# A change to a kernel

A Trainium2 kernel in Tile. Each change is traced through the code before it is run; then its result is given, and at the end why.

## The inputs

From the reference program:

~~~python
D_MODEL = 1024
BATCH = 1
SEQ = 512
DEPTH = 2
MEM_LEN = 256
HEAD_DIM = 64
N_SB_HEADS = 8
N_FOX_HEADS = 8
N_MEM_HEADS = 4
MEM_HEAD_DIM = 128
SB_W = N_SB_HEADS * HEAD_DIM
FOX_W = N_FOX_HEADS * HEAD_DIM
MEM_W = N_MEM_HEADS * MEM_HEAD_DIM
N_BRANCH = 3
IN_W = 3 * SB_W + 3 * FOX_W + N_FOX_HEADS + MEM_W
D_FF = ((8 * D_MODEL // 3 + 127) // 128) * 128
Q_BLOCK = 128
RMS_EPS = 1e-6
kernel_name = 'hybrid_sb_fox_mem_macaron'
_drawn_inputs = setup_inputs
def setup_inputs(seed: int = 0) -> dict:
    key = jax.random.key(seed)
    ks = jax.random.split(key, 32)
    L = DEPTH
    def w(k, shape, fan_in):
        return jax.random.normal(k, shape, jnp.float32) * (fan_in ** -0.5)
    def gain(k, shape):
        return 1.0 + 0.05 * jax.random.normal(k, shape, jnp.float32)
    return {
        'x': jax.random.normal(ks[0], (BATCH, SEQ, D_MODEL), jnp.float32),
        'mem': jax.random.normal(ks[1], (BATCH, MEM_LEN, D_MODEL), jnp.float32),
        'ffn1_pre_g': gain(ks[2], (L, D_MODEL)),
        'ffn1_post_g': gain(ks[3], (L, D_MODEL)),
        'ffn1_w_gate': w(ks[4], (L, D_MODEL, D_FF), D_MODEL),
        'ffn1_w_up': w(ks[5], (L, D_MODEL, D_FF), D_MODEL),
        'ffn1_w_down': w(ks[6], (L, D_FF, D_MODEL), D_FF),
        'mix_pre_g': gain(ks[7], (L, D_MODEL)),
        'mix_post_g': gain(ks[8], (L, D_MODEL)),
        'w_in': w(ks[9], (L, D_MODEL, IN_W), D_MODEL),
        'b_forget': 2.0 + 0.5 * jax.random.normal(ks[10], (L, N_FOX_HEADS), jnp.float32),
        'mem_norm_g': gain(ks[11], (D_MODEL,)),
        'w_mem_kv': w(ks[12], (L, D_MODEL, 2 * MEM_W), D_MODEL),
        'w_gate': w(ks[13], (L, D_MODEL, N_BRANCH * D_MODEL), D_MODEL),
        'b_gate': 0.02 * jax.random.normal(ks[14], (L, N_BRANCH * D_MODEL), jnp.float32),
        'w_br_sb': w(ks[15], (L, SB_W, D_MODEL), SB_W),
        'w_br_fox': w(ks[16], (L, FOX_W, D_MODEL), FOX_W),
        'w_br_mem': w(ks[17], (L, MEM_W, D_MODEL), MEM_W),
        'w_out': w(ks[18], (L, D_MODEL, D_MODEL), D_MODEL),
        'ffn2_pre_g': gain(ks[19], (L, D_MODEL)),
        'ffn2_post_g': gain(ks[20], (L, D_MODEL)),
        'ffn2_w_gate': w(ks[21], (L, D_MODEL, D_FF), D_MODEL),
        'ffn2_w_up': w(ks[22], (L, D_MODEL, D_FF), D_MODEL),
        'ffn2_w_down': w(ks[23], (L, D_FF, D_MODEL), D_FF),
    }
def setup_inputs(seed=0):
    import zlib
    import numpy as np
    out = dict(_drawn_inputs(seed))
    spreads = {}
    factors = {'mem_norm_g': 5.854, 'b_gate': 7.169}
    for name, (base, spread) in spreads.items():
        noise = np.random.default_rng([zlib.crc32(name.encode()), seed]).standard_normal(out[name].shape)
        drawn = base * np.exp(spread * noise) if base else spread * noise
        out[name] = __import__('jax').numpy.asarray(drawn.astype(out[name].dtype))
    for name, factor in factors.items():
        out[name] = (out[name] * factor).astype(out[name].dtype)
    return out
~~~

## The kernel

This version passes the check below. Parts that the changes do not touch are left out, as marked.

~~~python
import math
from contextlib import ExitStack
import concourse.bass as bass
import concourse.tile as tile
from concourse import mybir
from concourse.masks import make_identity
from concourse._compat import with_exitstack
F32 = mybir.dt.float32
F32R = mybir.dt.float32r
BF16 = mybir.dt.bfloat16
AF = mybir.ActivationFunctionType
ALU = mybir.AluOpType
AX = mybir.AxisListType
PSUM = bass.MemoryType.PSUM
P = 128
EPS = 1e-6
@with_exitstack
def kernel_body(
    ctx: ExitStack,
    tc: tile.TileContext,
    x: bass.AP,
    mem: bass.AP,
# ... lines 23 to 45 left out
):
    nc = tc.nc
    _, S, D = x.shape
    M = mem.shape[1]
    L = w_in.shape[0]
    NT = S // P
    ND = D // P
    MT = M // P
    HD = 64
    NP = 4
    NH = 8
    HEAD_ROWS = ((slice(0, HD), slice(HD, P), 0), (slice(HD, P), slice(0, HD), 1))
    NMH = 4
    NF = 22
    FC = 8
    NC = 2
    QF = 4
    TRI = (0, 512, 896, 1152)
    TRIW = 1280
    QLO = (0, 128, 256, 256)
    cst = ctx.enter_context(tc.tile_pool(name="cst", bufs=1))
    sb = ctx.enter_context(tc.tile_pool(name="sb", bufs=1))
    ps = ctx.enter_context(tc.tile_pool(name="ps", bufs=1, space=PSUM))
    nc.scalar.preload_act_table_set("natural_log_exp_and_others")
    ident = cst.tile([P, P], F32, name="ident")
    make_identity(nc, ident)
    ident16 = cst.tile([P, P], BF16, name="ident16")
    eps_t = cst.tile([P, 1], F32, name="eps_t")
    nc.vector.memset(eps_t[:], D * EPS)
    one_t = cst.tile([P, 1], F32, name="one_t")
    nc.vector.memset(one_t[:], 1.0)
    masks16 = cst.tile([P, P + 1], BF16, name="masks16")
    causal16, strict16 = masks16[:, 0:P], masks16[:, 1:P + 1]
    sel = cst.tile([104, NH], F32, name="sel")
    def tmp(name):
        return sb.tile([P, S], F32, tag="f32t", bufs=5, name=name)
    BUFS = {"u": 2, "v": 6, "q": 2, "k": 2, "o": 8, "tri": 2, "raw": 2, "rs": 1, "cs": 1, "wh": 4, "wl": 4, "f": 4}
    def stile(shape, tag, name, dt=F32R):
        return sb.tile(shape, dt, tag=tag, bufs=BUFS[tag], name=name)
    def blk(tag, name):
        return stile([P, 2, S], tag, name)
    def pbank(tag, name):
        return ps.tile([P, S], F32, tag=tag, bufs=4, name=name)
    gain_srcs = (ffn1_pre_g, ffn1_post_g, mix_pre_g, mix_post_g, ffn2_pre_g, ffn2_post_g)
    memg = cst.tile([P, ND], F32, name="memg")
    nbgate = cst.tile([P, L, 3 * ND], F32, name="nbgate")
    bfor = cst.tile([NH, L], F32, name="bfor")
    def vectors():
        vecs, n = tmp("vecs"), L * 3 * ND
        nc.gpsimd.dma_start(vecs[0:ND, 0:P], mem_norm_g.rearrange("(d p) -> d p", p=P))
        nc.gpsimd.dma_start(vecs[0:n, P:2 * P], b_gate.rearrange("l (d p) -> (l d) p", p=P))
        yield 0.0
        pt = pbank("z", "vecs_t")
        nc.tensor.transpose(pt[:, 0:ND], vecs[0:ND, 0:P], ident[0:ND, 0:ND])
        nc.tensor.transpose(pt[:, P:P + n], vecs[0:n, P:2 * P], ident[0:n, 0:n])
        nc.scalar.copy(memg[:], pt[:, 0:ND])
        nc.scalar.mul(nbgate[:].rearrange("p l d -> p (l d)"), pt[:, P:P + n], -1.0)
        yield 0.2
    def gain_row(i, l, tag, name):
        t = stile([P, D], tag, name, F32)
        nc.sync.dma_start(t[:], gain_srcs[i][l:l + 1, :].broadcast_to([P, D]))
        return t
# ... lines 108 to 121 left out
    HALVES = (slice(0, S // 2), slice(S // 2, S))
    FULL = slice(0, S)
    def split(h_ap, l_ap, src, scale=None):
        if scale is None:
            nc.scalar.copy(h_ap, src)
            nc.vector.tensor_tensor(l_ap, src, h_ap.bitcast(F32), ALU.subtract)
        else:
            nc.scalar.activation(h_ap, src, AF.Copy, scale=scale)
            nc.vector.scalar_tensor_tensor(l_ap, src, scale, h_ap.bitcast(F32), ALU.mult, ALU.subtract)
    def log1p_exp(t, z, bias=0.0):
        nc.scalar.activation(t, z, AF.Exp, bias=bias)
        nc.vector.tensor_scalar(t, t, 2.0 ** 62, None, ALU.min)
        nc.scalar.activation(t, t, AF.Ln, bias=one_t[:t.shape[0]])
    def sigmoid_neg(t, z, bias):
        log1p_exp(t, z, bias=bias)
        nc.vector.scalar_tensor_tensor(t, z, bias, t, ALU.add, ALU.max)
        nc.scalar.activation(t, t, AF.Exp, scale=-1.0)
    def mm3(pt, lh, ll, rh, rl, start, stop, free=False):
        nc.tensor.matmul(pt, lh, rh, start=start, stop=False, skip_group_check=free)
        nc.tensor.matmul(pt, lh, rl, start=False, stop=False, skip_group_check=free)
        nc.tensor.matmul(pt, ll, rh, start=False, stop=stop, skip_group_check=free)
    def gemm(pt, units, m, act, ks=None):
        last = sum(un.nk for un in units) - 1
        for un in units:
            for k in range(un.nk):
                kk = un.k0 + k
                if ks is not None and kk not in ks:
                    continue
                c = slice(m * P, (m + 1) * P)
                ah, al = act(kk)
                mm3(pt, un.h[:, k, c], un.l[:, k, c], ah, al, kk == 0, kk == last)
                yield 3 * pt.shape[1] * PE_US
    def quad_act(ts):
        return lambda k, c=FULL: (ts[k // 4][:, k % 4, 0, c], ts[k // 4][:, k % 4, 1, c])
    def list_act(ts):
        return lambda k, c=FULL: (ts[k][:, 0, c], ts[k][:, 1, c])
    PE_US = 1 / 2370.0
    class Unit:
        def __init__(self, src, k0, nk, c0, ncol, name, scale=None):
            self.tags = ("wh", "wl")
            self.src, self.k0, self.nk, self.c0, self.ncol, self.name, self.scale = src, k0, nk, c0, ncol, name, scale
            self.h = self.raw = None
        def waits(self):
            return self.raw is None and self.h is None
        def need(self):
            return 1
        def fetch(self):
            if not self.waits():
                return
            Q.fetched += 1
            self.raw = stile([P, self.nk, self.ncol], "raw", "raw_" + self.name, F32)
            nc.sync.dma_start(self.raw[:], self.src[self.k0 * P:(self.k0 + self.nk) * P, self.c0:self.c0 + self.ncol]
                              .rearrange("(k p) c -> p k c", p=P))
        def load(self):
            if self.h is not None:
                return
            self.fetch()
            self.split_from(self.raw[:])
            self.raw = None
            Q.fetched -= 1
            Q.fetch_ahead()
        def split_from(self, raw):
            shape = [P, self.nk, self.ncol]
            if isinstance(self.tags, str):
                both = stile([P, 2] + shape[1:], self.tags, "w_" + self.name)
                self.h, self.l = both[:, 0], both[:, 1]
            else:
                self.h = stile(shape, self.tags[0], "wh_" + self.name)[:]
                self.l = stile(shape, self.tags[1], "wl_" + self.name)[:]
            split(self.h, self.l, raw, scale=self.scale)
    class BlockUnit(Unit):
        BLOCKS = ((0, 0), (1, 0), (0, 0), (1, 1), (1, 1), (1, 1), (1, 0))
        def __init__(self, n, src, rows, k0, nk, ncol, keep, name):
            super().__init__(src, k0, nk, 0, ncol, name)
            self.n, self.rows, self.keep, self.fetched = n, rows, keep, False
        def waits(self):
            return not self.fetched
        def need(self):
            return 2 if self.n == 5 else 1
        def block(self, dst, b):
            r = (b[0] * self.rows + self.k0) * P
            nc.sync.dma_start(dst, self.src[r:r + self.nk * P, b[1] * self.ncol:(b[1] + 1) * self.ncol]
                              .rearrange("(k p) c -> p k c", p=P))
        def fetch(self):
            if self.fetched:
                return
            self.fetched = True
            Q.fetched += self.need()
            if self.n == 2:
                self.block(self.keep.get(self.k0), (0, 1))
            self.raw, self.raw2 = (stile([P, self.nk, self.ncol], "raw", f"raw{i}_" + self.name, F32)
                                   if i < self.need() else None for i in range(2))
            self.block(self.raw[:], self.BLOCKS[self.n])
            if self.raw2 is not None:
                self.block(self.raw2[:], (0, 1))
        def load(self):
            if self.h is not None:
                return
            self.fetch()
            src = r = self.raw[:]
            if self.n in (2, 3, 6):
                src = t = self.keep.get(self.k0)
                a, b = (r, t) if self.n == 3 else (t, r)
                nc.vector.tensor_tensor(t, a, b, ALU.subtract)
            elif self.n == 5:
                nc.vector.tensor_tensor(r, r, self.raw2[:], ALU.subtract)
            self.split_from(src)
            self.raw = None
            Q.fetched -= self.need()
            Q.fetch_ahead()
    class SumUnit(Unit):
        RING = ((0, 0), (0, 1), (1, 1), (0, 0), (0, 1), (1, 0), (1, 1))
        def __init__(self, n, src, c0, keep, name):
            super().__init__(src, 0, ND // 2, c0, QF // 2 * P, name, -1.0 if n == 6 else None)
            self.n, self.keep = n, keep
        def block(self, dst, b, k, nk):
            r, c = (b[1] * self.nk + k) * P, self.c0 + b[0] * self.ncol
            nc.sync.dma_start(dst, self.src[r:r + nk * P, c:c + self.ncol].rearrange("(k p) c -> p k c", p=P))
        def fetch(self):
            if not self.waits():
                return
            Q.fetched += 1
            if self.n in (2, 5):
                self.keep[self.n] = stile([P, self.nk, self.ncol], "o", "s_" + self.name, F32)
                self.block(self.keep[self.n][:], (1, 0) if self.n == 2 else (0, 0), 0, self.nk)
            self.raw = stile([P, self.nk, self.ncol], "raw", "raw_" + self.name, F32)
            self.block(self.raw[:], self.RING[self.n], 0, self.nk)
        def load(self):
            if self.h is not None:
                return
            self.fetch()
            src = r = self.raw[:]
            if self.n in (2, 3, 4, 5):
                src = t = self.keep[5 if self.n == 5 else 2][:]
                a, b, op = {2: (t, r, ALU.add), 3: (t, r, ALU.subtract), 4: (r, t, ALU.subtract),
                            5: (t, r, ALU.subtract)}[self.n]
                nc.vector.tensor_tensor(t, a, b, op)
            self.split_from(src)
            self.raw = None
            Q.fetched -= 1
            Q.fetch_ahead()
    class Keep:
        def __init__(self, make):
            self.make, self.got = make, {}
        def get(self, *key):
            if key not in self.got:
                self.got[key] = self.make(*key)
            return self.got[key]
    def wpair(src, ktiles, c0, name, scale=None):
        return [Unit(src, k, min(4, ktiles - k), c0, 256, f"{name}_{k}", scale) for k in range(0, ktiles, 4)]
    class Queue:
        AHEAD = 4
        def __init__(self):
            self.jobs, self.at, self.gen, self.hold = [], 0, None, False
            self.chains, self.t = [], 0.0
            self.fetched = 0
        def add(self, units, run, ready=None):
            self.jobs.append((units, run, ready))
            return len(self.jobs)
        def step(self, limit):
            while True:
                if self.gen is None:
                    if self.at >= limit:
                        return None
                    units, run, ready = self.jobs[self.at]
                    if ready is not None and not ready():
                        return None
                    for un in units:
                        un.load()
                    if not self.hold:
                        self.load_ahead()
                    self.gen = run()
                for us_ in self.gen:
                    return us_
                self.gen = None
                self.at += 1
        def load_ahead(self, n=AHEAD):
            ahead, i = 0, self.at + 1
            while i < len(self.jobs) and ahead < n:
                for un in self.jobs[i][0]:
                    un.load()
                    ahead += 1
                i += 1
            self.hold = False
        def load_next(self, n):
            for units, _, _ in self.jobs[self.at + 1:]:
                for un in units:
                    if un.h is None:
                        if n == 0:
                            return
                        un.load()
                        n -= 1
        def fetch_ahead(self):
            for units, _, _ in self.jobs[self.at:]:
                for un in units:
                    if un.waits():
                        if self.fetched + un.need() > BUFS["raw"]:
                            return
                        un.fetch()
        def until(self, n):
            while self.step(n) is not None:
                pass
        def spawn(self, chain):
            self.chains.append([self.t, chain])
        def weave(self, chain, limit, must=0):
            self.chains, self.t = [], 0.0
            if chain is not None:
                self.spawn(chain)
            while self.chains or self.at < must:
                c = min(self.chains, key=lambda c: c[0]) if self.chains else None
                if c is not None and c[0] <= self.t:
                    kind, us_ = next(c[1], (None, 0.0))
                    if kind is None:
                        self.chains.remove(c)
                    elif kind == "pe":
                        self.t += us_
                    else:
                        c[0] = self.t + us_
                    continue
                dt = self.step(limit)
                if dt is not None:
                    self.t += dt
                else:
                    assert self.chains or self.at >= must
                    self.t = max([self.t] + [min(c[0] for c in self.chains)] if self.chains else [self.t])
    Q = Queue()
    hT = []
    hsave = nc.dram_tensor("hsave", (NT, P, D), F32, kind="Internal").ap()
    HF = (slice(0, S), slice(S, D))
    def load_h(t, src=None):
        nc.sync.dma_start(hT[t][:], hsave[t] if src is None else src[t * P:(t + 1) * P, :])
    def new_h(name):
        hT[:] = [stile([P, D], "o", f"h{name}_{t}", F32) for t in range(NT)]
    assert D == 32 * 32
    RS = -16.0
    def rstd(st, a, b=None):
        s, m, y, w = st[:, a:a + 1], st[:, 3:4], st[:, 4:5], st[:, 5:6]
        if b is None:
            nc.scalar.activation(y, s, AF.Ln, bias=eps_t[:])
            nc.vector.tensor_scalar(m, s, D * EPS, None, ALU.add)
        else:
            nc.vector.tensor_scalar(m, s, st[:, b:b + 1], D * EPS, ALU.add, ALU.add)
            nc.scalar.activation(y, m, AF.Ln)
        nc.scalar.activation(y, y, AF.Exp, scale=-0.5)
        nc.vector.scalar_tensor_tensor(w, m, y, y, ALU.mult, ALU.mult)
        nc.vector.scalar_tensor_tensor(y, w, -3.0, y, ALU.add, ALU.mult)
        return y
    class Sub:
        def __init__(self, name, g_post, g_pre, half, tag):
            self.name, self.g_post, self.g_pre, self.half, self.tag = name, g_post, g_pre, half, tag
            self.done, self.us = set(), []
        def ready(self, tiles):
            return lambda: self.done.issuperset(tiles)
        def begin(self):
            self.fs = [stile([P, D], "f", f"f{self.name}_{t}", F32) for t in range(NT)]
        def gains(self):
            if self.g_post is not None:
                self.gp = gain_row(*self.g_post, self.tag, "gp" + self.name)
            if self.g_pre is not None:
                self.gq = gain_row(*self.g_pre, self.tag, "gq" + self.name)
            self.sf, self.sh = ([sb.tile([P, 6], F32, tag="ns" + x, bufs=NT, name=f"n{x}{self.name}_{t}")
                                 for t in range(NT)] for x in "fh")
        def squared(self, src, st, a, junk):
            nc.scalar.activation(junk, src, AF.Square, accum_out=st[:, a:a + 1])
        def scaled(self, dst, src, hf):
            c = RS * (0.5 if self.half else 1.0)
            nc.vector.scalar_tensor_tensor(dst, src, c, self.gp[:, HF[hf]], ALU.mult, ALU.mult)
        def alloc(self):
            if not self.us:
                self.us = [stile([P, 4, 2, S], "u", f"us_{self.name}_{i}") for i in range(2)]
        def result(self, t, hf, src):
            sq = tmp(f"sq{self.name}_{t}_{hf}")
            self.squared(src, self.sf[t], hf, sq[:])
            self.scaled(self.fs[t][:, HF[hf]], src, hf)
        def residual(self, t):
            r = rstd(self.sf[t], 0, 1)
            f, h = self.fs[t], hT[t]
            if self.g_pre is None:
                for c in HF:
                    nc.vector.scalar_tensor_tensor(h[:, c], f[:, c], r, h[:, c], ALU.mult, ALU.add)
                    nc.sync.dma_start(out[0, t * P:(t + 1) * P, c], h[:, c])
            else:
                nc.vector.scalar_tensor_tensor(h[:], f[:], r, h[:], ALU.mult, ALU.add)
                self.squared(h[:], self.sh[t], 0, f[:])
        def normed(self, t, save=True):
            r = rstd(self.sh[t], 0)
            nc.vector.scalar_tensor_tensor(self.fs[t][:], hT[t][:], r, self.gq[:], ALU.mult, ALU.mult)
            if save:
                nc.sync.dma_start(hsave[t], hT[t][:])
        def turned(self, t):
            self.alloc()
            ts_ = slice(t * P, (t + 1) * P)
            for hf in range(2):
                pt = pbank("z", f"ut{self.name}_{t}_{hf}")
                for e in range(4):
                    d = 4 * hf + e
                    nc.tensor.transpose(pt[:, e * P:(e + 1) * P], self.fs[t][:, d * P:(d + 1) * P], ident[:])
                split(self.us[hf][:, :, 0, ts_], self.us[hf][:, :, 1, ts_],
                      pt[:].rearrange("p (e q) -> p e q", e=4), scale=RS)
            self.done.add(t)
        def chain(self, t):
            self.residual(t)
            if self.g_pre is not None:
                yield ("wait", W_H)
                self.normed(t)
                yield ("wait", W_U + W_T * t)
                self.turned(t)
                yield ("pe", 0.9)
    W_H, W_U, W_T = 4.8, 4.2, 1.5
    def ffn(l, src, wg, wu, wd, dst, name, spare, aside=None):
# ... lines 432 to 435 left out
        def hidden(f, pg, pu):
            s = tmp(f"s{name}_{f}")
            nc.scalar.activation(s[:], pg[:], AF.Silu)
            if f < NC * FC:
                i = 2 * f // FC
                if f % (FC // 2) == 0:
                    hr[i] = stile([P, FC // 2, S], ("k", "tri")[f // FC], f"hr{name}_{i}", F32)
                nc.vector.tensor_tensor(hr[i][:, f % (FC // 2)], pu[:], s[:], ALU.mult)
                return
            nc.vector.tensor_tensor(s[:], pu[:], s[:], ALU.mult)
            hid[f] = blk(tags[f - NC * FC], f"hid{name}_{f}")
            split(hid[f][:, 0], hid[f][:, 1], s[:])
            if f == NF - 1:
                tc.keep_in_program_order(nc.scalar.preload_act_table_set("natural_log_exp_and_others"))
        def halved(f, ug, uu, half):
            if half == 0:
                st["p"] = [pbank("mm", f"p{x}{name}_{f + m}") for x in "gu" for m in range(2)]
            c = HALVES[half]
            for i, pt in enumerate(st["p"]):
                yield from gemm(pt[:, c], (ug, uu)[i // 2], i % 2, lambda k: act(k, c))
            Q.hold = False
            if half == 1:
                for m in range(2):
                    hidden(f + m, st["p"][m], st["p"][2 + m])
        def gates(f, ug):
            st[f] = [pbank("mm", f"pg{name}_{f + m}") for m in range(2)]
            for m in range(2):
                yield from gemm(st[f][m][:], ug, m, act)
        def ups(f, uu):
            for m in range(2):
                pu = pbank("mm", f"pu{name}_{f + m}")
                yield from gemm(pu[:], uu, m, act)
                hidden(f + m, st[f][m], pu)
        def down_out(t, hf, pt):
            f = dst.fs[t][:, HF[hf]]
            if hf == 0:
                nc.vector.tensor_tensor(f, f, pt[:], ALU.add)
                return f
            s = tmp(f"f{name}_{t}")
            nc.vector.tensor_tensor(s[:], f, pt[:], ALU.add)
            return s[:]
        def sums():
            places = (("o", "o"), ("o", "o"), ("q", "q"), ("v", "rs"))
            ts = [[stile([P, ND // 2, S // 2], g, f"t{name}_{i}_{x}") for x, g in enumerate(p)]
                  for i, p in enumerate(places)]
            st["t"] = ts
            tt, sub = nc.vector.tensor_tensor, ALU.subtract
            for k in range(0, ND // 2, 2):
                ks = slice(k, k + 2)
                b = lambda i, j, part: src.us[i][:, ks, part, HALVES[j]].bitcast(F32)
                b01, t, w = (sb.tile([P, 2, S // 2], F32, tag="f32t", bufs=5, name=f"{x}{name}_{k}") for x in ("b01", "t", "w"))
                out = lambda i, v: split(ts[i][0][:, ks], ts[i][1][:, ks], v)
                tt(b01[:], b(0, 1, 0), b(0, 1, 1), ALU.add)
                tt(t[:], b01[:], b(0, 0, 0), sub)
# ... lines 490 to 500 left out
        def quad(f, up, n, un):
            key = ("m", f, up, SUM[n])
            if n in (0, 1, 2):
                st[key] = pbank("mm", f"p{'gu'[up]}{name}_{f}_{n}")[:].rearrange("p (m q) -> p m q", m=2)
                if f % QF == 0 and n == 0 and not up:
                    hr[f // QF] = stile([P, QF, S], ("k", "tri")[f // FC], f"hr{name}_{f // QF}", F32)
            pt = st[key]
            if n in (0, 1, 4):
                i, j = ((0, 0), (1, 0), None, None, (1, 1))[n]
                bh, bl = (src.us[i][:, :, part, HALVES[j]] for part in range(2))
            else:
                bh, bl = st["t"][{2: 0, 3: 1, 5: 2, 6: 3}[n]]
            opens, ends = n in (0, 1, 2), n in (1, 4, 6)
            for k in range(ND // 2):
                for m in range(2):
                    c = slice(m * P, (m + 1) * P)
                    mm3(pt[:, m], un.h[:, k, c], un.l[:, k, c], bh[:, k], bl[:, k], opens and k == 0 and m == 0,
                        ends and k == ND // 2 - 1, free=True)
                    yield 3 * S // 2 * PE_US
            i, j = QTO[n]
            r = hr[f // QF][:, 2 * i:2 * i + 2, HALVES[j]]
            add, mult = ALU.add, ALU.mult
            if up and n in (0, 2, 3):
                st["c", f, i, j] = tmp(f"c{name}_{f}_{n}")[:].rearrange("p (m q) -> p m q", m=2)
            c = st.get(("c", f, i, j)) if up else r
            if n in (0, 2, 3):
                nc.scalar.copy(c, pt)
                return
            if n == 6:
                c = pt
            else:
                nc.vector.tensor_tensor(c, c, pt, add)
            if up:
                nc.vector.tensor_tensor(r, r, c, mult)
            else:
                nc.scalar.activation(r, c, AF.Silu)
        QTO = ((0, 0), (0, 0), (1, 1), (0, 1), (0, 1), (1, 1), (1, 0))
        def first_factor(ci, n):
            a = lambda i, j: hr[2 * ci + j][:, :, HALVES[i]]
            nm = f"{name}_{ci}_{n}"
            h, l = (stile([P, FC // 2, S // 2], "v", f"a{x}{nm}")[:] for x in "hl")
            if n == 2:
                st["s", ci] = stile([P, FC // 2, S // 2], "v", f"as{nm}", F32)[:]
            s = st.get(("s", ci))
            if n == 2:
                nc.vector.tensor_tensor(s, a(1, 0), a(1, 1), ALU.add)
            elif n == 3:
                nc.vector.tensor_tensor(s, s, a(0, 0), ALU.subtract)
            elif n == 4:
                nc.vector.tensor_tensor(s, a(0, 1), s, ALU.subtract)
            elif n == 5:
                nc.vector.tensor_tensor(s, a(0, 0), a(1, 0), ALU.subtract)
            src = (a(0, 0), a(0, 1), s, s, s, s, a(1, 1))[n]
            split(h, l, src, scale=-1.0 if n == 6 else None)
            st["a", ci, n] = h, l
        SUM = (0, 1, 2, 0, 2, 0, 0)
        TO = ((0, 0), (0, 0), (1, 1), (0, 1), (0, 1), (1, 1), (1, 0))
        def product(ci, n, uns):
            if n == 0 and ci == 0:
                dst.begin()
            if n < 6:
                first_factor(ci, n + 1)
            elif ci + 1 < NC:
                first_factor(ci + 1, 0)
            if n in (0, 1, 2):
                st["b", SUM[n]] = [pbank("z", f"pd{name}_{ci}_{n}_{e}") for e in range(2)]
            pts = st["b", SUM[n]]
            h, l = st["a", ci, n]
            opens, ends = n in (0, 1, 2), n in (1, 4, 6)
            for un in uns:
                for k in range(un.nk):
                    kk = un.k0 + k
                    for e in range(2):
                        c = slice(e * P, (e + 1) * P)
                        mm3(pts[e][:], h[:, kk, c], l[:, kk, c], un.h[:, k], un.l[:, k], opens and kk == 0,
                            ends and kk == FC // 2 - 1, free=True)
                        yield 3 * S * PE_US
            i, hf = TO[n]
            for e in range(2):
                f = dst.fs[2 * i + e][:, HF[hf]]
                if ci == 0 and n in (0, 2, 3, 6):
                    nc.scalar.copy(f, pts[e][:])
                else:
                    nc.vector.tensor_tensor(f, f, pts[e][:], ALU.add)
        def products(ci):
            def make(k0):
                if ci == 0:
                    return stile([P, 2, S], "o", f"bt{name}_{k0}", F32)[:]
                if k0 == 0:
                    st["bt"] = stile([P, 2, 2, S], "k", f"bt{name}", F32)
                return st["bt"][:, k0 // 2]
            keep, w = Keep(make), wd[l, ci * FC * P:(ci + 1) * FC * P]
            for n in range(7):
                uns = [BlockUnit(n, w, FC // 2, k, 2, S, keep, f"d{name}_{ci}_{n}_{k}") for k in range(0, FC // 2, 2)]
                yield uns, (lambda n=n, uns=uns: product(ci, n, uns))
        marks = {}
        def plain(f):
            ug = wpair(wg[l], ND, f * P, f"g{name}_{f}")
            uu = wpair(wu[l], ND, f * P, f"u{name}_{f}")
            return ug, uu, (ug, lambda: gates(f, ug)), (uu, lambda: ups(f, uu))
        ug, uu, _, _ = plain(0)
        marks["early"] = ug + uu
        for un, place in zip(ug + uu, ("tri", "tri", (spare, spare), (spare, spare))):
            un.tags = place
        Q.add(ug + uu, lambda: halved(0, ug, uu, 0), src.ready((0, 1)))
        Q.add([], lambda: halved(0, ug, uu, 1), src.ready(range(NT)))
        marks["first"] = len(Q.jobs)
        Q.add([], sums)
        for job in plain(2)[2:]:
            Q.add(*job)
        if name == "a0":
            Q.add([], vectors)
        ORDER = [(0, n) for n in range(6)] + [(1, 0), (0, 6)] + [(1, n) for n in range(1, 6)] + [None, (1, 6)]
        def quads(f):
            keeps = {}, {}
            for one in ORDER:
                if one is None:
                    yield None
                    continue
                up, n = one
                un = SumUnit(n, (wg, wu)[up][l], f * P, keeps[up], f"{'gu'[up]}{name}_{f}_{n}")
                yield [un], lambda up=up, n=n, un=un: quad(f, up, n, un)
        down0, down1 = products(0), products(1)
        mid = [job for f in (8, 10) for job in plain(f)[2:]]
        for at, job in enumerate(quads(4)):
            if at == 10:
                Q.add([], lambda: iter(first_factor(0, 0) or ()))
            Q.add(*(job or mid.pop(0)))
        Q.add(*next(down0))
        for job in mid:
            Q.add(*job)
            Q.add(*next(down0))
        for at, job in enumerate(quads(12)):
            if at in (4, 9):
                Q.add(*next(down0))
            Q.add(*(job or next(down0)))
        assert next(down0, None) is None
        Q.add(*next(down1))
        def reload(t):
            if t == 0:
                new_h("r" + name)
            load_h(t, x[0] if name == "a0" else None)
            return iter(())
        for i, f in enumerate(range(NC * FC, NF, 2)):
            for e, job in enumerate(plain(f)[2:]):
                if 2 * i + e < NT:
                    Q.add([], lambda t=2 * i + e: reload(t))
                Q.add(*job)
                Q.add(*next(down1))
        if aside is not None:
            Q.add([], aside)
        f0 = NC * FC
        hact = lambda k, c=FULL: (hid[f0 + k][:, 0, c], hid[f0 + k][:, 1, c])
        down(wd[l, f0 * P:], NF - f0, hact, down_out, f"d{name}", dst, marks)
        return marks
    def down(w, ktiles, act, emit, name, dst, marks, before=None):
        def group(hf, uns):
            pts = [pbank("mm", f"p{name}_{hf}_{t}") for t in range(NT)]
            yield from tiles(uns, pts, range(NT))
            srcs = [emit(t, hf, pts[t]) for t in range(NT)]
            for t in range(NT):
                dst.result(t, hf, srcs[t])
        def tiles(uns, pts, ts, done=None):
            for un in uns:
                for k in range(un.nk):
                    kk = un.k0 + k
                    for t, pt in zip(ts, pts):
                        ah, al = act(kk, slice(t * P, (t + 1) * P))
                        mm3(pt[:], ah, al, un.h[:, k], un.l[:, k], kk == 0, kk == ktiles - 1)
                        yield 3 * S * PE_US
                if done is not None:
                    done()
        def late(uns, t):
            Q.hold = True
            pts = [pbank("mm", f"p{name}_1_{t}")]
            last = t == NT - 1 and not marks["next"]
            yield from tiles(uns, pts, (t,), (lambda: Q.load_next(1)) if last else None)
            dst.result(t, 1, emit(t, 1, pts[0]))
            Q.spawn(dst.chain(t))
            if last:
                Q.hold = False
        uns = [[Unit(w, k, 2, hf * S, S, f"{name}_{hf}_{k}") for k in range(0, ktiles, 2)] for hf in range(2)]
        def first():
            for un in marks["next"] + uns[1]:
                un.load()
            if before is not None:
                before()
            dst.gains()
            yield from group(0, uns[0])
        Q.add(uns[0], first)
        marks["next"] = []
        Q.add(marks["next"], lambda: iter(()))
        marks["late"] = Q.add([], lambda: iter(()))
        for t in range(NT):
            marks["end"] = Q.add(uns[1] if t == 0 else [], lambda t=t: late(uns[1], t))
    mem_rstd = cst.tile([P, MT, 2], F32, name="mem_rstd")
    def mem_norm(l, mn):
        mn[:] = [stile([P, ND, M], "tri", f"mn{l}_{i}") for i in range(2)]
        raws = []
        for t in range(MT):
            raw = stile([P, D], "v", f"mraw{l}_{t}", F32)
            nc.sync.dma_start(raw[:], mem[0, t * P:(t + 1) * P, :])
            if l == 0:
                ss = mem_rstd[:, t]
                nc.scalar.activation(mn[t][:, 0:D // M], raw[:].rearrange("p (a b) -> p a b", b=M), AF.Square,
                                     accum_out=ss[:, 0:1])
                nc.vector.tensor_scalar(ss[:, 0:1], ss[:, 0:1], 1.0 / D, EPS, ALU.mult, ALU.add)
                nc.scalar.activation(ss[:, 1:2], ss[:, 0:1], AF.Ln)
                nc.scalar.activation(ss[:, 1:2], ss[:, 1:2], AF.Exp, scale=-0.5)
                nc.vector.tensor_scalar(ss[:, 0:1], ss[:, 0:1], ss[:, 1:2], None, ALU.mult)
                nc.vector.tensor_scalar(ss[:, 0:1], ss[:, 0:1], ss[:, 1:2], None, ALU.mult)
                nc.vector.tensor_scalar(ss[:, 0:1], ss[:, 0:1], -0.5, 1.5, ALU.mult, ALU.add)
                nc.vector.tensor_scalar(ss[:, 1:2], ss[:, 1:2], ss[:, 0:1], None, ALU.mult)
            nc.vector.tensor_scalar(raw[:], raw[:], mem_rstd[:, t, 1:2], None, ALU.mult)
            raws.append(raw)
        yield 0.0
        for i in range(ND // 2):
# ... lines 718 to 722 left out
            for j in range(2):
                d = 2 * i + j
                src = pt[:, j * M:(j + 1) * M]
                nc.scalar.activation(mn[0][:, d], src, AF.Copy, scale=memg[:, d:d + 1])
                nc.vector.scalar_tensor_tensor(mn[1][:, d], src, memg[:, d:d + 1],
                                               mn[0][:, d].bitcast(F32), ALU.mult, ALU.subtract)
            yield 0.45
    def mem_kv(l, mn, ks, vs):
        mact = lambda k: (mn[0][:, k], mn[1][:, k])
        def keys(c, un):
            kt = stile([P, 2, 2, M], "v", f"mk{l}_{c}")
            for m in range(2):
                pt = pbank("mm", f"pmk{l}_{c}_{m}")
                yield from gemm(pt[:, :M], un, m, mact)
                split(kt[:, 0, m], kt[:, 1, m], pt[:, :M])
            ks.append(kt)
        def values(c, un):
            vt = stile([P, 2, MT, 256], "v", f"mv{l}_{c}")
            pt = yield from vproj(un, mact, range(MT), f"pmv{l}_{c}")
            split(vt[:, 0].rearrange("p t c -> p (t c)"), vt[:, 1].rearrange("p t c -> p (t c)"), pt[:])
            vs.append(vt)
        for c in range(2):
# ... lines 745 to 750 left out
    def vproj(units, act, tiles, name):
        pt = pbank("mm", name)
        for i, t in enumerate(tiles):
            o = pt[:, i * 256:(i + 1) * 256]
            ts_ = slice(t * P, (t + 1) * P)
            for un in units:
                for k in range(un.nk):
                    ah, al = act(un.k0 + k)
                    first = i == 0 and un.k0 + k == 0
                    nc.tensor.matmul(o, ah[:, ts_], un.h[:, k], start=first, stop=False)
                    nc.tensor.matmul(o, ah[:, ts_], un.l[:, k], start=False, stop=False)
                    nc.tensor.matmul(o, al[:, ts_], un.h[:, k], start=False, stop=(i == 1 and un.k0 + k == ND - 1))
                    yield 768 * PE_US
        return pt
    def tri_tile(name):
        t = stile([P, 1 + 2 * TRIW // P, P], "tri", name)
        nc.gpsimd.memset(t[:, 0].bitcast(F32), 0.0)
        return t
    def tri_part(t, part, kt, lo=0):
        n = (1 + part) * TRIW // P if kt == NT - 1 else 1 + part * TRIW // P + TRI[kt] // P
        if lo:
            return t[:, 0:n + 1:n]
        return t[:, n:n + NT - kt]
    def attend(pv, j, vts, pj, tri, ot, name):
        r, rl, _ = HEAD_ROWS[j]
        for kt in range(NT):
            lo = QLO[kt]
            v = vts[kt // 2][:, 2 * (kt % 2) + pj, 2 * j:2 * j + 2, :].rearrange("p e c -> p (e c)")
            for part in range(2):
                nc.tensor.matmul(pv[:, lo:], v, tri_part(tri, part, kt, kt * P - lo), start=(kt == 0 and part == 0),
                                 stop=(kt == NT - 1 and part == 1), skip_group_check=True)
        s = tmp("s" + name)
        nc.scalar.copy(s[r], pv[rl])
        nc.vector.tensor_tensor(s[r], pv[r], s[r], ALU.add)
        split(ot[r, 0], ot[r, 1], s[r])
    def transposed(ptile, name):
        tri = tri_tile("pt" + name)
        for kt in range(NT):
            pt = pbank("z", f"pt{name}_{kt}")
            for i in range(kt, NT):
                nc.tensor.transpose(pt[:, i * P:(i + 1) * P], ptile[i][:, kt * P:(kt + 1) * P], ident[:])
            split(tri_part(tri, 0, kt), tri_part(tri, 1, kt), pt[:, kt * P:].rearrange("p (a b) -> p a b", b=P))
        return tri
    def stick_head(q, k, vts, pj, j, ot, name):
        ptile = []
        pzs = [pbank("z", f"z{name}_{i}") for i in range(NT)]
        for i, pz in enumerate(pzs):
            nc.tensor.matmul(pz[:, i * P:(i + 1) * P], ident16[:], strict16, start=True, stop=False,
                             skip_group_check=True)
        for i, pz in enumerate(pzs):
            w = (i + 1) * P
            wp = max(w, 256)
            qs = slice(i * P, (i + 1) * P)
            for kk in (j, 2 + j):
                nc.tensor.matmul(pz[:, :wp], q[:, j, qs], k[:, kk, :wp], start=False, stop=(kk == 2 + j),
# ... lines 806 to 821 left out
    def fox_pre(q, k, j, hd, cs, name):
        r, ro, _ = HEAD_ROWS[j]
        rs_ = slice(ro.start, min(ro.stop, 104))
        qk = stile([P, 2, S], "rs", "qk" + name)
        nc.gpsimd.tensor_copy(qk[r, 0], q[r, j])
        nc.gpsimd.tensor_copy(qk[r, 1], k[r, 2])
        nc.gpsimd.memset(qk[ro, 0].bitcast(F32), 1.0)
        nc.vector.tensor_scalar(qk[rs_, 1], cs[rs_].bitcast(F32), sel[rs_, hd:hd + 1], None, ALU.mult)
        return qk
    def fox_head(q, k, vts, pj, j, qk, ot, name, ahead):
        rc = slice(0, 104 if j == 0 else P)
        ptile = []
        for i in range(NT):
            w = (i + 1) * P
            wp = max(w, 256)
            pz = pbank("z", f"z{name}_{i}")
            qs = slice(i * P, (i + 1) * P)
            nc.tensor.matmul(pz[:, :wp], q[:, j, qs], k[:, j, :wp], start=True, stop=False)
            nc.tensor.matmul(pz[:, :wp], qk[rc, 0, qs], qk[rc, 1, :wp], start=False, stop=False)
            nc.tensor.matmul(pz[:, qs], ident16[:], causal16, start=False, stop=True)
            st = sb.tile([P, 2], F32, tag="st", bufs=8, name=f"st{name}_{i}")
# ... lines 843 to 856 left out
    def mem_head(q, ks, vs, hd, ot, name):
        scale = P ** -0.5
        pts = []
        for i2 in range(NT // 2):
            pz = pbank("z", f"z{name}_{i2}")
            for e in range(2):
                i = 2 * i2 + e
                qs = slice(i * P, (i + 1) * P)
                kk = ks[hd // 2]
                mm3(pz[:, e * M:(e + 1) * M], q[:, 0, qs], q[:, 1, qs],
                    kk[:, 0, hd % 2], kk[:, 1, hd % 2], e == 0, e == 1)
            st = sb.tile([P, 4], F32, tag="st4", bufs=4, name=f"st{name}_{i2}")
            p = tmp(f"p{name}_{i2}")
            nc.vector.tensor_reduce(st[:, 0:2], pz[:].rearrange("p (e m) -> p e m", e=2), AX.X, ALU.max, negate=True)
            nc.vector.tensor_scalar(st[:, 0:2], st[:, 0:2], scale, None, ALU.mult)
            for e in range(2):
                c = slice(e * M, (e + 1) * M)
                nc.scalar.activation(p[:, c], pz[:, c], AF.Exp, bias=st[:, e:e + 1], scale=scale,
                                     accum_out=st[:, 2 + e:3 + e])
            nc.vector.reciprocal(st[:, 2:4], st[:, 2:4])
            for e in range(2):
                c = slice(e * M, (e + 1) * M)
                nc.vector.tensor_scalar(p[:, c], p[:, c], st[:, 2 + e:3 + e], None, ALU.mult)
            pts.append(p)
# ... lines 881 to 883 left out
        for kt in range(MT):
            pt = pbank("z", f"pt{name}_{kt}")
            for i in range(NT):
                a = (i % 2) * M + kt * P
                nc.tensor.transpose(pt[:, i * P:(i + 1) * P], pts[i // 2][:, a:a + P], ident[:])
            c = slice(kt * S, (kt + 1) * S)
            split(tri[:, 0, c], tri[:, 1, c], pt[:])
        yield ("pe", 0.9)
        yield ("wait", W_MM1)
        pv = pbank("mm", "pv" + name)
        for kt in range(MT):
            c = slice(kt * S, (kt + 1) * S)
            vc = slice((hd % 2) * P, (hd % 2 + 1) * P)
            v = vs[hd // 2]
            mm3(pv[:], v[:, 0, kt, vc], v[:, 1, kt, vc], tri[:, 0, c], tri[:, 1, c], kt == 0, kt == MT - 1)
        split(ot[:, 0], ot[:, 1], pv[:])
        yield ("pe", 1.3)
    W_SB0, W_SB1 = 10.0, 4.2
    W_FX0, W_FX1 = 6.0, 4.2
    W_MM0, W_MM1 = 6.0, 6.0
    def forget_cumsum(l, act, holder):
        raw = stile([P, ND, NH], "cs", f"wfr{l}", F32)[:]
        with nc.allow_non_contiguous_dma(reason="eight columns"):
            nc.sync.dma_start(raw, w_in[l, :, 3072:3080].rearrange("(k p) c -> p k c", p=P))
        wf = stile([P, ND, 40], "v", f"wf{l}")
        nc.gpsimd.memset(wf[:].bitcast(F32), 0.0)
        split(wf[:, :, 0:NH], wf[:, :, 32:32 + NH], raw)
        pt = pbank("mm", f"pfl{l}")
        for k in range(ND):
            for part in range(2):
                nc.tensor.matmul(pt[:40], wf[:, k], act(k)[part], start=(k == 0 and part == 0),
                                 stop=(k == ND - 1 and part == 1))
            yield 2 * S * PE_US
        a, b = tmp(f"fa{l}")[:NH], tmp(f"fb{l}")[:NH]
# ... lines 918 to 923 left out
        cs = stile([P, S], "cs", f"cs{l}")
# ... lines 925 to 929 left out
    def mixing(l, src, ks, vs, dst):
        act = lambda k, c=FULL: quad_act(src.us)(k, c)
        st, marks = {}, {}
        def q_mem(c, un):
            for m in range(2):
                i = 2 * c + m
                pt = pbank("mm", f"pqm{l}_{i}")
                yield from gemm(pt[:], un, m, act)
                qm = blk("qk"[m], f"qm{l}_{i}")
                split(qm[:, 0], qm[:, 1], pt[:])
                st.setdefault("qm", []).append(qm)
        def v_half(br, c, un):
            for i in range(NT // 2):
                vt = stile([P, 4, 4, HD], "v", f"v{l}_{br}_{c}_{i}")
                st.setdefault(("v", br, c), []).append(vt)
                pt = yield from vproj(un, act, (2 * i, 2 * i + 1), f"pv{l}_{br}_{c}_{i}")
                split(vt[:, :, 0:4:3, :], vt[:, :, 1:3, :], pt[:].rearrange("p (a e c) -> p a e c", a=4, e=2))
        def proj(key, un, scale):
            nm = f"{key[0]}{l}_{key[1]}_{key[2]}"
            pt = pbank("mm", "p" + nm)
            yield from gemm(pt[:], [un], 0, act)
            if key[0] == "q":
                t = st[key] = blk("q", nm)
                for r, ro, j in HEAD_ROWS:
                    split(t[r, j], t[ro, j], pt[r], scale=scale)
            else:
                twice = key[1] == 0
                t = st[key] = stile([P, 4 if twice else 3, S], "k", nm)
                for r, ro, j in HEAD_ROWS:
                    split(t[r, j], t[r, 2 + j if twice else 2], pt[r])
                    if twice:
                        nc.gpsimd.tensor_copy(t[ro, j::2], t[r, j::2])
                    else:
                        nc.gpsimd.tensor_copy(t[ro, j], t[r, j])
        def project(br, p):
            base = br * 1536
            if p % 2 == 0:
                un = wpair(w_in[l], ND, base + 1024 + p * P, f"v{l}_{br}_{p}")
                Q.add(un, lambda: v_half(br, p // 2, un))
            for x, off, scale in (("q", 0, 0.125), ("k", 512, None)):
                un1 = Unit(w_in[l], 0, ND, base + off + p * P, P, f"{x}{l}_{br}_{p}")
                marks[br, p] = Q.add([un1], lambda x=x, un1=un1, scale=scale: proj((x, br, p), un1, scale))
# ... lines 972 to 1010 left out
        def reload():
            dst.begin()
            new_h(f"m{l}")
            for i in range(NT):
                load_h(i)
# ... lines 1016 to 1019 left out
            def mems():
                gens = [mem_head(st["qm"][i], ks, vs, i, st["o", 2][i], f"m{l}_{i}") for i in range(NMH)]
                def part(g):
                    for kind, us_ in g:
                        yield (kind, us_)
                        if kind == "wait":
                            return
                yield from part(gens[0])
                for i in range(NMH):
                    if i + 1 < NMH:
                        yield from ((k_, u_) for k_, u_ in part(gens[i + 1]) if k_ == "pe")
                    yield from gens[i]
# ... lines 1032 to 1045 left out
                            def pre(p, j):
                                if j == 2:
                                    p, j = p + 1, 0
                                if p < NP and (p, j) not in fx and ("k", br, p) in st:
                                    fx[p, j] = fox_pre(st["q", br, p], st["k", br, p], j, 2 * p + j, st["cs"], f"{l}_{p}_{j}")
# ... lines 1051 to 1056 left out
    LAYERS = range(L)
# ... lines 1058 to 1063 left out
    def begin():
        sub = subs[0]
        new_h("x")
        Q.hold = True
        nc.sync.dma_start(hT[0][:], x[0, 0:P, :])
        sub.gains()
        nc.sync.dma_start(hT[1][:], x[0, P:2 * P, :])
        Q.fetch_ahead()
        for t in range(2, NT):
            nc.sync.dma_start(hT[t][:], x[0, t * P:(t + 1) * P, :])
        sub.begin()
        for t in range(2):
            sub.squared(hT[t][:], sub.sh[t], 0, sub.fs[t][:])
            sub.normed(t, False)
        for t in range(2):
            sub.turned(t)
            Q.jobs[0][0][t].load()
        for t in range(2, NT):
            sub.squared(hT[t][:], sub.sh[t], 0, sub.fs[t][:])
            yield ("wait", 2.0)
            sub.normed(t, False)
            yield ("wait", 3.0)
            sub.turned(t)
            yield ("pe", 0.9)
    def boundary(before, must, limit):
        Q.until(before["late"])
        Q.weave(None, limit, must)
# ... lines 1091 to 1109 left out
_INS = ['x', 'mem', 'ffn1_pre_g', 'ffn1_post_g', 'ffn1_w_gate', 'ffn1_w_up', 'ffn1_w_down',
# ... lines 1111 to 1113 left out
def kernel(**inputs):
# ... lines 1115 to 1119 left out
    for name in _INS:
        a = _np.ascontiguousarray(inputs[name])
        arrays[f"in_{name}_dram"] = a
        args.append(nc.dram_tensor(f"in_{name}_dram", a.shape, mybir.dt.from_np(a.dtype), kind="ExternalInput").ap())
    args.append(nc.dram_tensor("out_0_dram", (1, 512, 1024), F32, kind="ExternalOutput").ap())
# ... lines 1125 to 1129 left out
~~~

## The check

Each version is built for the chip and then run in the instruction-level simulator with its race detector on. The run must end, and the outputs must be finite and agree with the reference within bounds. A version can fail by a data race, a semaphore race, a deadlock, NaN or inf, wrong values, a read of memory that it has not written, or a refusal by the build. The simulator fills memory that was never written with NaN and refuses most reads of bytes that still belong to an earlier tile. Tile gives a tile its slot at its first write; tiles of one tag take their slots in the order in which the code first writes them, while other ready work may be reordered; a deadlock over slots is found when the kernel is built.

## Change 1, to the kernel above

~~~diff
--- before.py
+++ after.py
@@ -180,7 +180,7 @@
             self.raw = None
             Q.fetched -= 1
             Q.fetch_ahead()
-        def split_from(self, raw):
+        def take(self):
             shape = [P, self.nk, self.ncol]
             if isinstance(self.tags, str):
                 both = stile([P, 2] + shape[1:], self.tags, "w_" + self.name)
@@ -188,6 +188,8 @@
             else:
                 self.h = stile(shape, self.tags[0], "wh_" + self.name)[:]
                 self.l = stile(shape, self.tags[1], "wl_" + self.name)[:]
+        def split_from(self, raw):
+            self.take()
             split(self.h, self.l, raw, scale=self.scale)
     class BlockUnit(Unit):
         BLOCKS = ((0, 0), (1, 0), (0, 0), (1, 1), (1, 1), (1, 1), (1, 0))
@@ -240,16 +242,32 @@
         def fetch(self):
             if not self.waits():
                 return
-            Q.fetched += 1
+            Q.fetched += self.need()
             if self.n in (2, 5):
                 self.keep[self.n] = stile([P, self.nk, self.ncol], "o", "s_" + self.name, F32)
                 self.block(self.keep[self.n][:], (1, 0) if self.n == 2 else (0, 0), 0, self.nk)
+            if self.n in (0, 1, 6):
+                self.raw = [sb.tile([P, 2, self.ncol], F32, tag="f32t", bufs=5, name=f"raw{i}_" + self.name)
+                            for i in range(2)]
+                for i, t in enumerate(self.raw):
+                    self.block(t[:], self.RING[self.n], 2 * i, 2)
+                return
             self.raw = stile([P, self.nk, self.ncol], "raw", "raw_" + self.name, F32)
             self.block(self.raw[:], self.RING[self.n], 0, self.nk)
+        def need(self):
+            return 0 if self.n in (0, 1, 6) else 1
         def load(self):
             if self.h is not None:
                 return
             self.fetch()
+            if self.n in (0, 1, 6):
+                self.take()
+                for i, t in enumerate(self.raw):
+                    k = slice(2 * i, 2 * i + 2)
+                    split(self.h[:, k], self.l[:, k], t[:], scale=self.scale)
+                self.raw = None
+                Q.fetch_ahead()
+                return
             src = r = self.raw[:]
             if self.n in (2, 3, 4, 5):
                 src = t = self.keep[5 if self.n == 5 else 2][:]
@@ -258,7 +276,7 @@
                 nc.vector.tensor_tensor(t, a, b, op)
             self.split_from(src)
             self.raw = None
-            Q.fetched -= 1
+            Q.fetched -= self.need()
             Q.fetch_ahead()
     class Keep:
         def __init__(self, make):
~~~

### Trace

1. The diff, hunk by hunk.
 - `Unit.split_from` is divided: `take()` makes the `wh`/`wl` (or single tag) tiles, and `split_from` calls it and then `split`.
 - `SumUnit.fetch` adds `self.need()` to `Q.fetched`. For n in (0, 1, 6) it makes two `f32t` tiles `[P, 2, 256]` F32 in place of one `raw` tile, with two DMAs of two k-blocks each.
 - A new `SumUnit.need` returns 0 for n in (0, 1, 6), else 1.
 - `SumUnit.load` gets a branch for n in (0, 1, 6): `take()`, two splits by k-slices, then `Q.fetch_ahead()`.
 - The last decrement of `Q.fetched` uses `need()`.

2. `take` and the old users. `split_from` still creates the same tiles in the same order and then splits. `BlockUnit` and plain `Unit` see no difference. Closed by `self.take()` as the first line of `split_from`.

3. Shapes and bytes. `QF // 2 * P` = 256 columns, and nk = ND // 2 = 4. Each new tile is 2 * 256 * 4 = 2048 bytes per partition, equal to `tmp`'s `[P, S]` F32, so the `f32t` slot size is unchanged. `block(t[:], RING[n], 2 * i, 2)` reads rows from `(b[1] * 4 + 2i) * 128`, 256 of them: i = 0 gives k 0 and 1, i = 1 gives k 2 and 3. This is the old four-block read in two halves.

4. The splits. `self.h[:, k]` with k = slice(0, 2) or slice(2, 4) is `[P, 2, 256]`, matching `t[:]`. For n = 6, scale -1.0 goes through `activation` Copy and `scalar_tensor_tensor`, as before. All four k-blocks of `h` and `l` are written before `quad` reads them. Values are right.

5. State tests. `waits()` is `self.raw is None and self.h is None`. After `fetch`, raw is a list, so it is false; after `load`, h is set. No double fetch.

6. Does `need()` = 0 leave anything to limit how many `f32t` tiles are fetched? `fetch_ahead` stops only at `self.fetched + un.need() > BUFS["raw"]`, with `BUFS["raw"]` = 2. With fetched = 2 and need 0 the test is 2 > 2, false, so the unit is fetched whatever the count. Only a unit whose need is not 0 stops the walk. The number of consecutive need-0 units therefore matters.

7. The unit order after `sums`: plain(2) gives G2a, G2b, U2a, U2b. Then `ORDER` for quads(4) gives g0, g1, g2, g3, g4, g5, u0, g6, u1, u2, u3, u4, u5, then the plain pair, then u6. Need-0 runs: g0, g1 (4 tiles) and u0, g6, u1 (6 tiles). `f32t` has 5 slots.

8. First run. `halved` sets `Q.hold = False` in half 0, so the half 1 job calls `load_ahead`, which loads G2a, G2b, U2a, U2b. On loading G2b, U2a and U2b are outstanding (fetched = 2), so g0 and g1 are fetched: 4 `f32t` tiles. Loading U2a then fetches g2, and U2b fetches g3.

9. Does that stop `sums`, which wants b01, t and w from `f32t`? One slot remains. `hidden(0)` and `hidden(1)` use it in turn. Then b01 takes it, and t needs a release by g0's split. That split needs a `wh` slot, held by G2a, G2b, U2a, U2b. The gates(2) matmuls free G2a; they read `src.us` and need two `mm` banks freed by `hidden(0)` and `hidden(1)`, none of them from `sums`. The splits are ready work that can pass t. A slowdown here, no cycle. Some lines of `sums` are left out, and nothing rests on them.

10. Second run. At gates(2), `load_ahead` counts U2a, U2b, g0, g1; loading g0 and g1 leaves fetched at 2 (g2, g3), and g4 stops the walk since 3 > 2. At ups(2), before `self.gen = run()`, `load_ahead` counts g0, g1, g2, g3. Loading g2 brings fetched to 1; g4 is fetched (2), g5 stops. Loading g3 brings it to 1; g5 is fetched (2), and the walk goes on: u0 (2 tiles), g6 (2), u1 (2), then u2 stops. So the code writes u0a, u0b, g6a, g6b, u1a, u1b in `f32t` consecutively, before ups(2)'s body is traced.

11. Next in `f32t` order come the `s` tiles of `hidden(2)` and `hidden(3)`, from `s = tmp(f"s{name}_{f}")`. Tiles of one tag are first written in code order, so s2 cannot be written before u1b. u1b is the sixth; the five slots hold u0a, u0b, g6a, g6b, u1a. u1b needs one of these read and released.

12. Can u0's split run early, as g0's did in step 9? It writes a `wh` tile with 4 slots in order: G2a, G2b, U2a, U2b, g0, g1, g2, g3, g4, g5, u0. u0 is eleventh, so seven earlier tiles must be released first. The four plain ones go with gates(2) and ups(2); three more need the matmuls of quads among g0 onwards. g6 and u1 stand later still.

13. Can quad g0 run? Its first act is `st[key] = pbank("mm", ...)`, with 4 `mm` banks. Order before it: pg2, pg3 from `gates`, pu2, pu3 from `ups`: all four. pg2 and pu2 are read only in `hidden(2)`: `nc.scalar.activation(s[:], pg[:], AF.Silu)` and then the multiply. Both need s2. pg3 and pu3 need s3, later again.

14. The circle: s2 waits for u1b's slot; u1b for a release from u0, g6 or u1; that for a `wh` slot at place 11; that for quad matmuls; those for an `mm` bank; that for `hidden(2)`, which writes s2. No reordering breaks it, since each link is a slot or data dependency.

15. Could the old code have met this? There every SumUnit raised `Q.fetched` by 1 and used `raw`, so `f32t` held no fetch that depended on `wh`. The circle comes from `need()` 0 together with the shared tag.

16. Weighing. Values, shapes and bytes hold. The first run of four tiles only narrows `f32t`; the second, of six, closes a circle of slots in the first ffn on every schedule, before any numbers exist. The forecast is a deadlock found when the kernel is built.

Verdict before the run: it deadlocks (chance of passing: 4 in 100).

### Result

The version deadlocked.

~~~text
DeadlockException: Deadlock detected!
Tile cs0_3821 (needed by I-3822, InstMemset from kernel.py::943) is waiting for a slot of tag 'cs' of pool 'sb' (bufs=1); all of that tag's slots are held by wfr0_3788.
Tile qk0_0_0_5875 (needed by I-5878, InstMemset from kernel.py::846) is waiting for a slot of tag 'rs' of pool 'sb' (bufs=1); all of that tag's slots are held by ta0_3_1_474.
Tile bta0_0_1249 (needed by I-1250, InstDMACopy from kernel.py::205) is waiting for a slot of tag 'o' of pool 'sb' (bufs=8); all of that tag's slots are held by s_ga0_4_2_354, s_ga0_4_5_587, s_ua0_4_2_672, s_ua0_4_5_870, ta0_0_0_467, ta0_0_1_468, ta0_1_0_469, ta0_1_1_470.
Tile pga0_4_0_676 (needed by I-678, InstMatmult from kernel.py::140) is waiting for a slot of tag 'mm' of pool 'ps' (bufs=4); all of that tag's slots are held by pga0_2_525, pga0_3_526, pua0_2_603, pua0_3_631.
Tile wh_ga0_4_4_668 (needed by I-670, InstTensorCopy from kernel.py::126) is waiting for a slot of tag 'wh' of pool 'sb' (bufs=4); all of that tag's slots are held by wh_ga0_4_0_513, wh_ga0_4_1_519, wh_ga0_4_2_576, wh_ga0_4_3_583.
Tile raw1_ua0_4_1_600 (needed by I-602, InstDMACopy from kernel.py::241) is waiting for a slot of tag 'f32t' of pool 'sb' (bufs=5); all of that tag's slots are held by raw0_ga0_4_6_595, raw0_ua0_4_0_591, raw0_ua0_4_1_599, raw1_ga0_4_6_596, raw1_ua0_4_0_592.
Tile raw_ua0_4_5_872 (needed by I-873, InstDMACopy from kernel.py::241) is waiting for a slot of tag 'raw' of pool 'sb' (bufs=2); all of that tag's slots are held by raw_ua0_4_3_708, raw_ua0_4_4_837.
If the tiles on a line above must be live at the same time, raise bufs= for their tag or give some of them another tag.
  line 1143, in kernel: with tile.TileContext(nc) as tc:
~~~

## Trying a fix

Steps 10 to 14 found this: raw1_ua0_4_1 is the sixth tile, and the five 'f32t' holders are u0, g6 and half of u1. wh_ga0_4_4 and pga0_4_0 are the 'wh' and 'mm' links. Unloaded half-tile fetches need their own limit.

~~~diff
--- before.py
+++ after.py
@@ -252,4 +252,5 @@
                 for i, t in enumerate(self.raw):
                     self.block(t[:], self.RING[self.n], 2 * i, 2)
+                Q.halves += 1
                 return
             self.raw = stile([P, self.nk, self.ncol], "raw", "raw_" + self.name, F32)
@@ -266,4 +267,5 @@
                     k = slice(2 * i, 2 * i + 2)
                     split(self.h[:, k], self.l[:, k], t[:], scale=self.scale)
+                Q.halves -= 1
                 self.raw = None
                 Q.fetch_ahead()
@@ -294,4 +296,5 @@
             self.chains, self.t = [], 0.0
             self.fetched = 0
+            self.halves = 0
         def add(self, units, run, ready=None):
             self.jobs.append((units, run, ready))
@@ -334,5 +337,5 @@
                 for un in units:
                     if un.waits():
-                        if self.fetched + un.need() > BUFS["raw"]:
+                        if self.fetched + un.need() > BUFS["raw"] or (un.need() == 0 and self.halves):
                             return
                         un.fetch()
~~~

Before ups(2), only u0 stays fetched without a traced split; two slots are held and three serve s2 and s3. In sums, g0 plus b01, t and w make exactly five. In the up quads, u6's two tiles plus two live c tiles make four. Splits of half-tile units already traced wait only for earlier matmuls or the current job's. Left-out lines of sums and later early loading remain the risk; values do not change. Chance of passing: 85 in 100.

The patched version passed the check.

The patch cures the fault for the check; the patched version was not run on a chip. It gives up fetching a second half-tile unit ahead, and since the walk returns there, g2 and g3 behind g1 wait as well. "only u0 stays fetched without a traced split" is true of `f32t` alone: g4 and g5 stand in `raw`. The sums count rests partly on left-out lines, which the pass does not prove.

## Why change 1 failed

The rule that decides the case is the stated Tile rule that tiles of one tag are first written in code order: the `s` tiles of `hidden(2)` and `hidden(3)` cannot pass an earlier fetch that waits for a slot. That wait is read from the code; the message lists one waiter per tag. Its lines for `cs`, `rs`, `o` and `raw` are likely knock-on waits.

On a chip. The build stops while the instructions are being ordered, so no program exists and nothing reaches a chip.

The trace in hindsight. The forecast was right. Steps 10 and 11 decided it: step 10 derived the run of six tiles and step 11 the one left without a slot, and the message agrees. Steps 12 and 13 recount correctly. The failing run bears out step 9: `wh_ga0_4_0_513` to `wh_ga0_4_3_583` hold `wh` slots and the `f32t` holders are the second run, so the first run of four tiles did not stop the build. Step 9 touches left-out lines of `sums`, and says so. The patched version keeps the half tiles and limits only how many units are fetched ahead, which fits step 6: the missing limit was the fault, not the shared tag alone.

To carry over. When a prefetch is moved to a shared tag and exempted from its counter, count the tiles that exempt units can hold at once, together with the other live tiles of that tag, against its `bufs`, then check whether a later tile of the same tag must be written before those prefetches can be consumed.
